# A change to a kernel

A Trainium2 kernel in raw Bass. Each change is traced through the code before it is run; then its result is given, and at the end why.

## The inputs

From the reference program:

~~~python
D_MODEL = 1024
BATCH = 1
SEQ = 256
DEPTH = 4
GRID_W = 64
CTX_LEN = 256
N_MIXERS = 3
EPS = 1e-6
NEG_INF = -1e30
ROPE_BASE = 10000.0
ADA_STD = 0.02
A_HEADS = 16
A_KV_HEADS = 4
A_HEAD_DIM = 64
A_WINDOW = 128
A_BLOCK = 128
A_WIDTH = A_HEADS * A_HEAD_DIM
A_KV_WIDTH = A_KV_HEADS * A_HEAD_DIM
A_IN = 2 * A_WIDTH + 2 * A_KV_WIDTH
B_HEADS = 8
B_NOPE = 128
B_ROPE = 64
B_VDIM = 128
B_Q_RANK = 256
B_KV_RANK = 128
B_BLOCK = 128
B_WIDTH = B_HEADS * B_VDIM
B_IN = B_Q_RANK + B_KV_RANK + B_ROPE + B_WIDTH
C_HEADS = 4
C_QK_DIM = 128
C_V_DIM = 256
C_QK_WIDTH = C_HEADS * C_QK_DIM
C_WIDTH = C_HEADS * C_V_DIM
C_CONV = 5
C_CHUNK = 128
C_IN = 2 * C_QK_WIDTH + 3 * C_WIDTH + 4 * C_HEADS
F_BIAS = 3.0
DEPTH_2 = 1
HEAD_DIM = 64
NSA_HEADS = 8
NSA_KV_GROUPS = 2
SWA_HEADS = 8
SWA_KV_GROUPS = 2
FOX_HEADS = 8
MIX_WIDTH = 8 * HEAD_DIM
N_BRANCH = 3
Q_BLOCK = 128
CMP_LEN = 32
CMP_STRIDE = 16
CMP_HIDDEN = 256
SLC_LEN = 64
SLC_TOPK = 8
NSA_WINDOW = 256
SWA_WINDOW = 128
def setup_inputs(seed=0):
    out = dict(first_inputs(seed))
    for name, value in second_inputs(seed + 1).items():
        if name != "x":
            out[name + "_2"] = value
    return out
def setup_inputs(seed=0):
    import zlib
    import numpy as np
    out = dict(_drawn_inputs(seed))
    spreads = {}
    factors = {'l0_sink': 8.0,
     'l1_g_qa': 3.462,
     'l3_sink': 8.0,
     'norm_mix_2': 3.319,
     'qk_gain_2': 5.247,
     'cmp_pos_2': 4.487,
     'sinks_2': 22.164,
     'conv_b_2': 6.197,
     'norm_ffn_2': 4.503}
    for name, (base, spread) in spreads.items():
        noise = np.random.default_rng([zlib.crc32(name.encode()), seed]).standard_normal(out[name].shape)
        drawn = base * np.exp(spread * noise) if base else spread * noise
        out[name] = jnp.asarray(drawn.astype(out[name].dtype))
    for name, factor in factors.items():
        out[name] = (out[name] * factor).astype(out[name].dtype)
    return out
~~~

## The kernel

This version passes the check below. Parts that the changes do not touch are left out, as marked.

~~~python
from contextlib import ExitStack
import numpy as np
import concourse.bass as bass
from concourse import mybir
F32 = mybir.dt.float32
ALU = mybir.AluOpType
ACT = mybir.ActivationFunctionType
AX_X = mybir.AxisListType.X
P = 128
D = 1024
DC = D // P
SEQ = 256
LT = SEQ // P
TILES = 2 * LT
HALF = 512
STRIP = 32
BLOCK = DC * HALF
# ... lines 18 to 27 left out
B_HEADS, B_NOPE, B_ROPE, B_V = 8, 128, 64, 128
B_QR, B_KVR = 256, 128
C_HEADS, C_QK, C_V, C_TAPS = 4, 128, 256, 5
HEADS2, DIM2 = 8, 64
N_CMP, CMP_LEN, CMP_STRIDE, CMP_HID = 15, 32, 16, 256
FF = 2816
FFC = FF // P
FIRST_ORDER = [0, 2, 1, 4, 3, 6, 5, 7]
# ... lines 36 to 41 stand in the diff
LOWEST = -3.0e38
KINDS = ("window", "latent", "mlstm", "window")
NEXT = (1, 2, 3, "s")
# ... lines 45 to 50 left out
def weight_blocks():
    blocks = []
    blocks += [(f"0 ada {i}", BLOCK) for i in range(EARLY)]
    for layer, kind in enumerate(KINDS):
# ... lines 55 to 62 left out
        else:
            blocks += [(f"{layer} v0", BLOCK), (f"{layer} gates", DC * 16)]
            blocks += [(f"{layer} {n}", BLOCK) for n in ("qk0", "qk1", "v1", "o0", "o1", "z0", "z1")]
        if kind != "window":
            blocks += [(f"{layer + 1} ada {i}", BLOCK) for i in range(EARLY)]
        if layer + 1 < len(KINDS):
            blocks += [(f"{layer} out0", BLOCK), (f"{layer + 1} ada 4", BLOCK), (f"{layer} out1", BLOCK), (f"{layer + 1} ada 5", BLOCK)]
# ... lines 70 to 77 stand in the diff
    return blocks
BLOCKS = weight_blocks()
BLOCK_AT = {name: i for i, (name, _) in enumerate(BLOCKS)}
WINDOW_QKV = [("q", 0)]
for _c in range(1, 8):
    WINDOW_QKV += [("q", _c), ("q rope", _c - 1)]
WINDOW_QKV += [("k", 0), ("q rope", 7), ("k", 1), ("k rope", 0), ("v", 0), ("k rope", 1), ("v", 1), ("v", 2), ("v", 3)]
# ... lines 85 to 96 stand in the diff
BRANCH_AT, BRANCH_END, _spent = [[] for _ in range(BRANCH_STEPS)], {}, 0.0
# ... lines 98 to 107 stand in the diff
    va = lambda n: ("va" * n)[:n]
    out = []
    for layer, kind in enumerate(KINDS):
        last = layer == len(KINDS) - 1
# ... lines 112 to 117 left out
        if kind == "window":
            owners = "".join("v" if what in ("q rope", "k rope") else "a" for what, _ in WINDOW_QKV)
# ... lines 120 to 141 left out
        for t in range(q_tiles):
            out += [(f"{layer} y1", "v")]
            if t:
                out += [(f"{NEXT[layer]} hT", "va")]
            elif not last:
                out += [(f"{layer + 1} ada9", "v")]
# ... lines 148 to 159 stand in the diff
STAGES = {}
OWNERS = ""
GROUP_STAGE = []
for _stage, _owners in group_stages():
    STAGES.setdefault(_stage, []).extend(range(len(OWNERS), len(OWNERS) + len(_owners)))
# ... lines 165 to 170 left out
BANK_OF, BEFORE, _holder = [], [], {}
# ... lines 172 to 176 left out
V_UPTO = [0]
# ... lines 178 to 180 left out
Z_CHUNKS = [h // 2 + 2 * e for h in QUAD_HEAD for e in range(2)]
# ... lines 182 to 184 left out
VECTORS = {}
_at = 0
for _n, _k in ([(f"{i} {n}", k) for i in range(len(KINDS)) for n, k in (("g_pre", 8), ("g_post", 8), ("b_ada", 24))]
               + [("0 sink", 16), ("3 sink", 16), ("g_qa", 2), ("g_kva", 1), ("conv", 40), ("b_gate", 16),
                  ("g_head", 8), ("norm_mix", 8), ("norm_ffn", 8), ("gain", 6), ("pos", 32), ("sinks2", 8),
                  ("forget", 8), ("ff_conv", 66), ("ff_bias", 22), ("cmp_mask", 30), ("cmp_any", 2)]):
# ... lines 191 to 195 left out
def groups_of(stage):
    return STAGES[stage]
def build(nc, dram, out):
    with ExitStack() as ctx:
        def sbuf(name, shape):
            return ctx.enter_context(nc.sbuf_tensor(name, shape, F32))
        sems = {}
        def flag(name):
            if name not in sems:
                sems[name] = ctx.enter_context(nc.semaphore(name.replace(" ", "_")))
            return sems[name]
# ... lines 207 to 209 left out
        strip_sum = sbuf("strip_sum", [P, STRIP])
# ... lines 211 to 231 left out
        X, XN, HT, QT, KT, V, Z, R = (region(i) for i in range(8))
# ... lines 233 to 236 left out
        hT, qT, kT = feats(HT), feats(QT), feats(KT)
        diag = XN[:, 0:2048].rearrange("p (r h n) -> p r h n", r=2, h=2)
        zT = feats(Z)
# ... lines 240 to 251 left out
        gate_logits, small_logits = probs_t[0:16, 1, :], probs_t[:, 1, 0:SEQ]
        hT2 = HT[:, 0:2048].rearrange("p (c t) -> p c t", c=DC)
        qk = region(3, 2)[:, 0:2 * 2432].rearrange("p (t n) -> p t n", t=LT)
        vv = KT[:, 768:768 + 2 * 1184].rearrange("p (t n) -> p t n", t=LT)
        qkT = region(5, 2)[:, 0:19 * SEQ].rearrange("p (c t) -> p c t", c=19)
# ... lines 257 to 264 left out
        merge = [[arena[:, 4096 * m + 2048 + D * t:4096 * m + 2048 + D * (t + 1)] for t in range(LT)]
                 for m in range(3)]
# ... lines 267 to 273 left out
        shifted = spare[:, 0:1024].rearrange("p (w g t) -> p w g t", w=2, g=2)
        windows = spare[:, 1024:2048].rearrange("p (w c s) -> p w c s", w=2, c=16)
        hid = KT[:, 3136:3136 + 512].rearrange("p (w n) -> p w n", w=2)
        hidT = KT[:, 3648:3648 + 120].rearrange("p (w k n) -> p w k n", w=2, k=2)
        kc = KT[0:30, 3768:3832]
        vc = KT[0:N_CMP, 3832:3960].rearrange("p (g d) -> p g d", g=2)
        kcT = KT[:, 3960:3975]
        small = probs.rearrange("p b n -> p (b n)")
        cscore = small[:, 0:240].rearrange("p (t h n) -> p t h n", t=LT, h=HEADS2)
# ... lines 283 to 290 left out
        vcol = lambda name: vec[:, VECTORS[name][0]:VECTORS[name][0] + VECTORS[name][1]]
        bank = [ctx.enter_context(nc.psum_tensor(f"bank{i}", [P, HALF], F32)) for i in range(8)]
# ... lines 293 to 296 left out
        made, saved_v, saved_a = flag("made"), flag("saved_by_vector"), flag("saved_by_scalar")
# ... lines 298 to 310 left out
        def wait_saved(eng, stage, upto_group=None):
            groups = groups_of(stage)
            by_v, by_a = saved_counts(groups[-1 if upto_group is None else upto_group - 1] + 1)
            if by_v:
                eng.wait_ge(saved_v, by_v)
            if by_a:
                eng.wait_ge(saved_a, by_a)
        def owner(g, who):
            return OWNERS[g] == who
        def rows(t):
            return slice(t * P, (t + 1) * P)
        attention = {}
        window, first_pair, n_pairs = {}, {}, 0
        for layer in (0, 3):
# ... lines 325 to 350 left out
        for kind in ("sliding", "forget", "selected"):
            for t in (1, 0):
                n = P * (t + 1)
                for q in range(2):
                    for part in ("selected", "window") if kind == "selected" else (kind,):
                        i = ("selected", "window", "sliding", "forget").index(part)
                        values = []
                        for j in range(2):
# ... lines 359 to 364 left out
                            branch_pairs.append(dict(
                                part=part, t=t, n=n, heads=heads, queries=qc, keys=kc_at,
# ... lines 367 to 370 left out
                        branch_quads.append(dict(
                            part=part, t=t, first=part != "window", last=part != "selected",
# ... lines 373 to 381 left out
        for t in range(TILES):
            for h in range(C_HEADS):
                for d in range(2):
                    if t >= LT:
                        seen = [s for s in range(LT, TILES) if (s <= t if d == 0 else s >= t)]
                        a, b = P * seen[0], P * (seen[-1] + 1)
                        mask = masks[:, 1, 0:2 * P][:, P * 2 - (b - a):] if d == 0 else masks[:, 2, 0:b - a]
                    else:
                        seen = [s for s in range(TILES) if s >= LT or (s <= t if d == 0 else s >= t)]
# ... lines 391 to 395 left out
        for layer, kind in enumerate(KINDS):
# ... lines 397 to 438 left out
        for layer in range(len(KINDS)):
            z_before[layer], y_before[layer] = tanhs_before, total
            total += 2 * (LT if layer == 3 else TILES)
            tanhs_before += DC
# ... lines 443 to 449 stand in the diff
                return [(qk[:, t, 2048:2432], ps[:, 0:384], None, None), (vv[:, t, 1024:1152], ps[:, 384:512], None, None)]
            return [(vv[:, t, HALF * (b - 5):HALF * (b - 4)], ps[:, :], None, None)]
        def turned_pair(gain):
            return lambda i, ps: [(hT2[:, 4 * (i % 2) + j, rows(i // 2)], ps[:, rows(j)],
                                   vcol(gain)[:, 4 * (i % 2) + j:4 * (i % 2) + j + 1], None) for j in range(4)]
        def turned_qk(i, ps):
# ... lines 456 to 463 left out
        def _(pe):
            mm = nc.tensor.matmul
            def begin(g):
                assert g == groups_begun[0], (g, groups_begun, GROUP_STAGE[g])
                groups_begun[0] += 1
                return free_bank(g)
            def free_bank(g):
                if BEFORE[g] is not None:
                    by_v, by_a = saved_counts(BEFORE[g] + 1)
                    if owner(BEFORE[g], "v"):
                        pe.wait_ge(saved_v, by_v)
                    else:
                        pe.wait_ge(saved_a, by_a)
                return bank[BANK_OF[g]]
# ... lines 478 to 487 left out
            def weights_done():
                block_free_at.append(groups_begun[0])
            def turn_group(g, sources):
                ps = begin(g)
                at = 0
                for src in sources:
                    k, m = src.shape
                    last = nc.tensor.transpose(ps[0:m, at:at + k], src, ident[0:k, 0:k])
                    at += k
                last.then_inc(made, 1)
            def by_chunk(w, width, a, b):
                return lambda k: w[:, k * width + a:k * width + b]
            def token_major(groups, name, src, tiles, chunks=DC, width=HALF, a=0, b=HALF):
                w = by_chunk(weights(name), width, a, b)
                for g, t in zip(groups, tiles):
                    last = project(g, [(src[:, k, rows(t)], w(k)) for k in range(chunks)])
                return last
# ... lines 505 to 552 left out
            def merge_products(j, chunks):
                g = STAGES["s m"][j - 1] if j else STAGES["s m0"][0]
                if chunks[0] == 0:
                    begin(g)
                w = weights(f"s m{j // 2}")
                for k in chunks:
                    last = mm(bank[BANK_OF[g]][:, :], hT2[:, k, rows(j % 2)], w[:, k * HALF:(k + 1) * HALF],
                              start=(k == 0), stop=(k == DC - 1))
                if chunks[-1] == DC - 1:
                    last.then_inc(made, 1)
                    if j % 2:
                        weights_done()
            def strips(g, pairs, n):
# ... lines 566 to 569 left out
                last.then_inc(made, 1)
            def cumulated():
# ... lines 572 to 575 left out
                mm(ps[:, 8:16], upto, logf[:, 1, :], start=False, stop=True).then_inc(made, 1)
            def cumulated_turn():
                wait_saved(pe, "s cum")
# ... lines 579 to 582 left out
                last.then_inc(made, 1)
# ... lines 584 to 588 left out
            def hidden_turn(w):
                wait_saved(pe, "s hid", w + 1)
                ps = begin(STAGES["s hidT"][w])
                for k in range(2):
                    last = mm(ps[:, 30 * k:30 * k + 30], hid[:, w, rows(k)], strip_sum[:, 0:30], start=True, stop=True)
# ... lines 594 to 600 stand in the diff
                for g in range(2):
                    for k in range(2):
                        last = mm(ps[0:N_CMP, DIM2 * (g + 1):DIM2 * (g + 2)], hidT[:, 1, k, N_CMP * g:N_CMP * (g + 1)],
# ... lines 604 to 618 stand in the diff
                turn_group(STAGES["s pT"][i], [cscore[:, t, 4 * (i % 2) + j, :] for j in range(4)])
            def branch_products(i):
                m, half, t = branch_of[i]
                pe.wait_ge(b_saved, 8 * (BRANCH_ORDER.index(m) + 1))
                w = weights(f"s branch{m}")
# ... lines 624 to 627 left out
            def branch_step(i):
                for name, k in BRANCH_AT[i]:
# ... lines 630 to 633 left out
                    elif name == "cumT":
                        cumulated_turn()
                    elif name == "hid":
# ... lines 637 to 649 stand in the diff
                        branch_products(k)
            def modulation_blocks(layer, which):
                for i in which:
                    modulation_products(layer, i, range(DC))
# ... lines 654 to 658 left out
            def turn_tile(stage, t, before):
                pe.wait_ge(flag("normed"), before + t + 1)
                for half in range(2):
                    turn_group(groups_of(stage)[2 * t + half], [xn[:, t, rows(4 * half + j)] for j in range(4)])
            def wait_tile(stage, t):
                wait_saved(pe, stage, 2 * t + 2)
# ... lines 665 to 707 left out
            def attend_branches():
                n, groups_before = len(branch_pairs), groups_begun[0]
                def scores(i):
# ... lines 711 to 720 left out
                    for e in range(2):
                        at = slice(64 * e, 64 * e + 64)
# ... lines 723 to 800 left out
                        for s, tile in enumerate(q["tiles"]):
# ... lines 802 to 804 left out
                                          start=(s == 0), stop=(s == len(q["tiles"]) - 1))
# ... lines 806 to 897 left out
            for layer, kind in enumerate(KINDS):
# ... lines 899 to 931 left out
                elif kind == "latent":
# ... lines 933 to 958 left out
                    groups = list(groups_of(f"{layer} v"))
# ... lines 960 to 965 left out
                else:
# ... lines 967 to 987 left out
                    groups = groups_of(f"{layer} o")
# ... lines 989 to 1001 left out
                    last.then_inc(made, 1)
                    wait_saved(pe, f"{layer} cum")
# ... lines 1004 to 1014 left out
                output_projection(layer, tiles)
            pe.wait_ge(flag("table_in"), 16)
# ... lines 1017 to 1040 stand in the diff
            pe.wait_ge(flag("qk_normed"), LT)
            for i, g in enumerate(groups_of("s qkT")):
# ... lines 1043 to 1048 stand in the diff
            for i in range(8, 11):
                branch_products(i)
            turn_merged = lambda t: [turn_group(STAGES["s yT"][2 * t + half], [merged[:, t, rows(4 * half + j)] for j in range(4)])
# ... lines 1052 to 1055 left out
            groups = groups_of("s out")
            for t in range(LT):
                wait_tile("s yT", t)
                for half in range(2):
                    token_major([groups[2 * t + half]], f"s out{half}", mergedT, [t])
                    if (t, half) == (0, 0):
                        pe.wait_ge(flag("merged_ready"), 2)
                        turn_merged(1)
                    if (t, half) == (1, 0):
# ... lines 1065 to 1073 stand in the diff
                                  start=(k == 0), stop=(k == DC - 1))
# ... lines 1075 to 1083 stand in the diff
                if f % 2:
                    weights_done()
            late = FFC - FFC % 4
            for f in range(late):
                w = weights(f"s down{f // 4}")
                pe.wait_ge(saved_v, V_UPTO[groups[f] + 1])
# ... lines 1090 to 1096 left out
            for t in range(LT):
                for half in range(2):
                    for f in range(late, FFC):
                        pe.wait_ge(saved_v, V_UPTO[groups[f] + 1])
# ... lines 1101 to 1104 left out
        def _(dve):
# ... lines 1106 to 1113 left out
            def wait_made(g):
                dve.wait_ge(made, g + 1)
                return bank[BANK_OF[g]]
            def save(stage, outputs, part=None):
                for i, g in enumerate(groups_of(stage)):
                    if not owner(g, "v") or (part is not None and i not in part):
                        continue
                    ps = wait_made(g)
                    for dst, src, by, plus in outputs(i, ps):
                        if by is None:
                            last = vec_op.tensor_copy(dst, src)
                        elif plus is None:
                            last = vec_op.tensor_scalar(dst, src, by, None, ALU.mult)
                        else:
                            last = vec_op.tensor_scalar(dst, src, by, plus, ALU.mult, ALU.add)
                    last.then_inc(saved_v, 1)
            def save_modulation(layer, i):
# ... lines 1131 to 1133 left out
                else:
                    at = slice(4 * (i // 2), 4 * (i // 2) + 4)
# ... lines 1136 to 1176 left out
            def save_tile(layer, t):
                if layer == 4:
                    save("s hT", turned_pair("norm_mix"), range(2 * t, 2 * t + 2))
                else:
                    save(f"{layer} hT", modulated(layer), range(2 * t, 2 * t + 2))
# ... lines 1182 to 1189 left out
            def gate_values(layer, tiles, a=0, b=None):
                for i in range(a, 2 * tiles if b is None else b):
                    ps = wait_made(z_group(layer, i))
                    dve.wait_ge(flag("z_tanh"), z_before[layer] + i + 1)
                    at = z[:, i % tiles, HALF * (i // tiles):HALF * (i // tiles + 1)]
                    vec_op.scalar_tensor_tensor(at, at, 1.0, ps[:, :], ALU.add, ALU.mult).then_inc(saved_v, 1)
            def gate_feature_values(layer, tiles, i):
                ps, n = wait_made(z_group(layer, i)), P * tiles
                dve.wait_ge(flag("z_tanh"), z_before[layer] + i + 1)
                at = zT[:, Z_CHUNKS[i], 0:n]
# ... lines 1200 to 1235 left out
            def attend(key):
# ... lines 1237 to 1260 left out
                for i in range(n + OUT_LAG):
                    beside_step(key, i)
                    if i < n:
                        row_maximum(i)
                    if i >= OUT_LAG:
# ... lines 1266 to 1277 stand in the diff
                    for k in range(2):
                        last = vec_op.tensor_tensor(windows[:, w, 8 * a:8 * a + 8, N_CMP * k:N_CMP * (k + 1)], src[:, :, k, :],
                                                    pos[:, :, 0, :].broadcast_to([P, 8, N_CMP]), ALU.add)
                last.then_inc(flag("windows_ready"), 1)
            def save_cumulated():
                ps = wait_made(STAGES["s cum"][0])
                vec_op.tensor_scalar(gsum[:, 0:LT, :], ps[:, 0:16].rearrange("p (t n) -> p t n", t=LT), -1.0, None, ALU.mult)\
                    .then_inc(saved_v, 1)
            def save_cumulated_turn():
# ... lines 1287 to 1290 left out
                dve.wait_ge(saved_v, V_UPTO[g + 1])
# ... lines 1292 to 1294 left out
            def save_compressed():
                ps = wait_made(STAGES["s cmp"][0])
                vec_op.tensor_copy(kc, ps[0:30, 0:DIM2])
                vec_op.tensor_copy(vc[:, :, :], ps[0:N_CMP, DIM2:3 * DIM2].rearrange("p (g d) -> p g d", g=2)).then_inc(saved_v, 1)
# ... lines 1299 to 1301 left out
            def save_compressed_keys():
                gain = vcol("gain")
# ... lines 1304 to 1318 stand in the diff
                for t in (1, 0):
                    step(vec_op.tensor_reduce(cstat[:, t, 0, :], cscore[:, t], AX_X, ALU.max))
                settle()
                for t in (1, 0):
                    vec_op.tensor_tensor(cscore[:, t], cscore[:, t], cstat[:, t, 0, :].unsqueeze(2).broadcast_to([P, HEADS2, N_CMP]),
                                         ALU.subtract).then_inc(flag("cshift_ready"), 1)
# ... lines 1325 to 1339 left out
            def save_compressed_turn(i):
                ps = wait_made(STAGES["s pT"][i])
                vec_op.tensor_copy(pcT[:, 1 - i // 2, 4 * (i % 2):4 * (i % 2) + 4, :], ps[0:N_CMP, :].rearrange("p (h t) -> p h t", h=4))\
                    .then_inc(saved_v, 1)
            def save_branch(i):
                (m, half, t), g = branch_of[i], STAGES["s branch"][i]
                cols = slice(HALF * half, HALF * (half + 1))
# ... lines 1347 to 1350 left out
                vec_op.scalar_tensor_tensor(dst, merge[m][t][:, cols], 1.0, ps[:, :], ALU.add, ALU.mult).then_inc(saved_v, 1)
                if m != BRANCH_ORDER[0]:
                    dve.wait_ge(saved_v, V_UPTO[g + 1])
# ... lines 1354 to 1360 left out
            def branch_step(i):
                for name, k in BRANCH_END.get(i, ()):
                    if name == "cum":
                        save_cumulated()
                    elif name == "cumT":
                        save_cumulated_turn()
                    elif name == "cmp":
                        save_compressed()
# ... lines 1369 to 1377 stand in the diff
                        save_branch(k)
                if i == STEP_OF["cumT", 0] + 2:
                    dve.wait_ge(flag("branch_tanh"), 1)
                    step(vec_op.tensor_scalar(gates2[:, :, 0:24], gates2[:, :, 0:24], 0.5, 0.5, ALU.mult, ALU.add))
# ... lines 1382 to 1388 stand in the diff
                def row_maximum(i):
                    q, slot, s = branch_pairs[i], 2 * (i % PAIRS), 2 * i % SLOTS
# ... lines 1391 to 1394 left out
                    for e in range(2):
                        dve.wait_ge(b_scores, 2 * i + e + 1)
                        h = q["heads"][e]
                        vec_op.tensor_tensor_reduce(
                            branch_rows[:, slot + e, 0:q["n"]], score_bank[e][:, 0:q["n"]],
                            q["masks"][e], -1.0, neg_sink[:, h:h + 1] if q["part"] == "sliding" else -LOWEST,
                            ALU.add, ALU.min, stat[:, 0, s + e:s + e + 1]).then_inc(b_max, 1)
# ... lines 1402 to 1424 left out
            def mlstm(layer):
# ... lines 1426 to 1455 left out
                cum = ps[:, 0:32].rearrange("p (t n) -> p t n", t=TILES)
# ... lines 1457 to 1514 left out
                def normalise_head(j):
                    t, h = j // C_HEADS, j % C_HEADS
                    dve.wait_ge(flag("roots_done"), root_at[f"{layer} head {j}"])
                    cols = slice(C_V * h, C_V * (h + 1))
# ... lines 1519 to 1538 left out
            def residual(layer, tiles):
                groups = y_groups(layer)
                def gated(i):
                    half, t = i // tiles, i % tiles
                    ps = wait_made(groups[i])
                    dve.wait_ge(flag("y_squared"), y_before[layer] + i + 1)
                    cols = slice(HALF * half, HALF * (half + 1))
                    vec_op.tensor_tensor(y[:, t, cols], ps[:, :], gate_rows[:, t // LT, cols], ALU.mult).then_inc(saved_v, 1)
                for t in range(tiles):
                    gated(t)
                if layer < 3:
# ... lines 1550 to 1560 stand in the diff
                    if layer < 3 and t == tiles - 1:
                        save_modulation(layer + 1, 10)
                    normalise(f"{NEXT[layer]} pre", t)
# ... lines 1564 to 1635 left out
            vec_op.tensor_tensor(rev, ps[0:16, 0:384], rev_mask, ALU.add).then_inc(saved_v, 1)
# ... lines 1637 to 1645 left out
            vec_op.tensor_scalar(half_gain[:, 8:11], gain.rearrange("p (a b) -> p a b", b=2)[:, :, 0],
                                 float(DIM2) ** -0.5, None, ALU.mult).then_inc(flag("gains_ready"), 1)
# ... lines 1648 to 1654 left out
            ps = wait_made(STAGES["s small"][0])
            vec_op.tensor_copy(gates2[:, :, :], ps[:, 0:64].rearrange("p (t n) -> p t n", t=LT)).then_inc(saved_v, 1)
            dve.wait_ge(saved_v, V_UPTO[STAGES["s small"][0] + 1])
            step(vec_op.tensor_tensor(gsum[:, 0:LT, :], gates2[:, :, 24:32],
# ... lines 1659 to 1674 stand in the diff
            for i in range(8, 11):
                save_branch(i)
            save("s yT", turned_merged, range(0, 2))
            save_branch(11)
            for i, g in enumerate(groups_of("s out")):
                t, half = i // 2, i % 2
                cols = slice(HALF * half, HALF * (half + 1))
                ps = wait_made(g)
                vec_op.tensor_tensor(x[:, t, cols], x[:, t, cols], ps[:, :], ALU.add).then_inc(saved_v, 1)
# ... lines 1684 to 1703 left out
            for t in range(LT):
                for half in range(2):
                    cols = slice(HALF * half, HALF * (half + 1))
# ... lines 1707 to 1709 left out
        def _(sc):
            act_op = nc.scalar.activation
            def wait_made(g):
                sc.wait_ge(made, g + 1)
                return bank[BANK_OF[g]]
            def save(stage, outputs, part=None):
                for i, g in enumerate(groups_of(stage)):
                    if not owner(g, "a") or (part is not None and i not in part):
                        continue
                    ps = wait_made(g)
                    for dst, src, by, plus in outputs(i, ps):
                        if by is None:
                            last = act_op(dst, src, ACT.Copy)
                        else:
                            last = act_op(dst, src, ACT.Identity, bias=0.0 if plus is None else plus, scale=by)
                    last.then_inc(saved_a, 1)
# ... lines 1726 to 1733 left out
            def save_tile(layer, t):
                if layer == 4:
                    save("s hT", turned_pair("norm_mix"), range(2 * t, 2 * t + 2))
                else:
                    save(f"{layer} hT", modulated(layer), range(2 * t, 2 * t + 2))
            def gate_tanh(layer, tiles, a=0, b=None):
                for i in range(a, 2 * tiles if b is None else b):
                    ps = wait_made(z_group(layer, i))
                    at = z[:, i % tiles, HALF * (i // tiles):HALF * (i // tiles + 1)]
# ... lines 1743 to 1796 left out
            def attend_branches():
# ... lines 1798 to 1805 left out
                def save_turned(i):
# ... lines 1807 to 1810 left out
                    act_op(branch_turned[:, i % PAIRS, 0:w], turned_bank[i % 2][:, 0:w], ACT.Copy).then_inc(b_tsaved, 1)
                for i in range(n + QUAD_OUT):
                    if i == STEP_OF["cumT", 0] + 1:
# ... lines 1814 to 1820 stand in the diff
                    if QUAD_TURN <= i < n + QUAD_TURN:
                        save_turned(i - QUAD_TURN)
                    branch_step(i)
            def save_merge(j):
                ps = wait_made(STAGES["s m"][j - 1] if j else STAGES["s m0"][0])
                t, c = j % 2, j // 2
                act_op(merge[c // 2][t][:, HALF * (c % 2):HALF * (c % 2 + 1)], ps[:, :], ACT.Tanh, scale=0.5).then_inc(saved_a, 1)
            def save_hidden(w):
                ps = wait_made(STAGES["s hid"][w])
                act_op(hid[:, w, :], ps[:, 0:CMP_HID], ACT.Copy).then_inc(saved_a, 1)
            def save_hidden_turn(w):
                ps = wait_made(STAGES["s hidT"][w])
                act_op(hidT[:, w], ps[:, 0:60].rearrange("p (k n) -> p k n", k=2), ACT.Gelu_apprx_tanh).then_inc(saved_a, 1)
            def forget_rows_below():
                wait_saved(sc, "s cumT")
# ... lines 1836 to 1838 left out
            def square_compressed():
                wait_saved(sc, "s cmp")
                act_op(hid[0:30, 0, 0:DIM2], kc, ACT.Square, accum_out=sq[0:30, 76:77]).then_inc(flag("kc_squared"), 1)
            def compressed_exponentials():
                for at, t in enumerate((1, 0)):
                    sc.wait_ge(flag("cshift_ready"), at + 1)
                    act_op(cscore[:, t], cscore[:, t], ACT.Exp).then_inc(flag("cexp_ready"), 1)
            def save_compressed_turn(i):
                ps = wait_made(STAGES["s pT"][i])
                act_op(pcT[:, 1 - i // 2, 4 * (i % 2):4 * (i % 2) + 4, :], ps[0:N_CMP, :].rearrange("p (h t) -> p h t", h=4), ACT.Copy)\
                    .then_inc(saved_a, 1)
# ... lines 1850 to 1859 left out
            def softplus(target, logits, value):
                sc.wait_ge(flag("forget_ready"), value)
                at = flag("softplus_step")
# ... lines 1863 to 1947 left out
            for layer, kind in enumerate(KINDS):
# ... lines 1949 to 1967 left out
                elif kind == "latent":
                    for t, g in enumerate(groups_of(f"{layer} down")):
# ... lines 1970 to 1974 left out
                        act_op(down[:, t, :], ps[:, 0:384], ACT.Copy).then_inc(saved_a, 1)
# ... lines 1976 to 1990 left out
            def square_qk(t):
                act_op(squares[t][0], qk[:, t, 0:2048], ACT.Square)
                act_op(squares[t][1], qk[:, t, 2048:2432], ACT.Square).then_inc(flag("qk_squared"), 1)
# ... lines 1994 to 1996 left out
            for t in range(LT):
                square_qk(t)
# ... lines 1999 to 2010 stand in the diff
                sc.wait_ge(saved_v, V_UPTO[STAGES["s out"][2 * t + 1] + 1])
                square_x(t)
# ... lines 2013 to 2015 left out
            for f in range(FFC):
                sc.wait_ge(flag("ff_pre_ready"), f + 1)
                if f >= 2:
                    sc.wait_ge(saved_v, V_UPTO[STAGES["s ff"][f - 2] + 1])
                act_op(ff_act[:, f % 2, :], ff_pre[:, f % 2, :], ACT.Gelu_apprx_tanh).then_inc(flag("ff_gelu"), 1)
# ... lines 2021 to 2136 left out
    for layer, kind in enumerate(KINDS):
# ... lines 2138 to 2163 left out
    at, cols = 0, {}
# ... lines 2165 to 2167 left out
        cols[n] = w_in[:, at:at + k]
# ... lines 2169 to 2185 left out
        at = slice(2 * P * i, 2 * P * (i + 1))
# ... lines 2187 to 2196 left out
    for layer in range(len(KINDS)):
# ... lines 2198 to 2273 left out
~~~

## The check

Each version is built for the chip and then run in the instruction-level simulator with its race detector on. The run must end, and the outputs must be finite and agree with the reference within bounds. A version can fail by a data race, a semaphore race, a deadlock, NaN or inf, wrong values, a read of memory that it has not written, or a refusal by the build. The simulator fills memory that was never written with NaN and refuses most reads of bytes that still belong to an earlier tile. The race detector takes semaphore waits and drains, with what follows from them, as order. Queue order serves between TensorE's matmuls and transposes, except in the row-tile case below; on another engine it does not order a compute instruction's write after an earlier compute instruction's read, whatever the distance. It also counts as data races, when nothing orders them, two engines on one PSUM bank and 32-partition quadrant, reads included; two matmuls from different row tiles of one tiling mode into one bank and quadrant; and two Pool instructions in which different Q7 cores both read or both write the same 16 partitions, the cores being counted from each operand's start partition. A wait on an engine's compute instruction covers its earlier compute instructions. Most reads of SBUF or PSUM bytes last written under another tensor's name are refused, padding included.

## Change 1, to the kernel above

~~~diff
--- before.py
+++ after.py
@@ -36,6 +36,8 @@
 BUCKETS = 32
 BRANCH_ORDER = (1, 2, 0)
 BEFORE_BRANCHES = 5
+SC_PARTS = 8
+P_ORDER = [(0, 0), (1, 0), (0, 1), (1, 1)] + [(b, t) for b in range(2, 7) for t in range(2)]
 EARLY = 4
 EPS = 1e-6
 NEG = -1e30
@@ -70,8 +72,8 @@
         else:
             blocks += [(f"{layer} out0", BLOCK), (f"{layer} out1", BLOCK)]
     blocks += [(f"s p{i}", BLOCK) for i in range(6)] + [("s small", DC * 32), ("s p6", BLOCK)]
-    blocks += [("s cmp_k", BLOCK), ("s m0", BLOCK), ("s cmp_v", BLOCK), ("s cmp_w2", 4 * DIM2)]
-    blocks += [(f"s m{i}", BLOCK) for i in range(1, 6)]
+    blocks += [("s m0", BLOCK), ("s cmp_k", BLOCK), ("s cmp_v", BLOCK), ("s m1", BLOCK), ("s cmp_w2", 4 * DIM2)]
+    blocks += [(f"s m{i}", BLOCK) for i in range(2, 6)]
     blocks += [(f"s branch{i}", BLOCK) for i in BRANCH_ORDER] + [("s out0", BLOCK), ("s out1", BLOCK)]
     blocks += [(f"s ff{i}", BLOCK) for i in range(FFC // 2)]
     blocks += [(f"s down{i}", D * min(4, FFC - 4 * i)) for i in range((FFC + 3) // 4)]
@@ -85,12 +87,17 @@
 LATENT_Q = [entry for _c in range(4) for entry in (("rope", _c), ("nope", 2 * _c), ("nope", 2 * _c + 1), ("turned", _c))]
 QK_TURNS = [(4, 5), (6, 7), (18,), (8, 9), (10, 11), (12, 13), (14, 15), (0, 1), (2, 3), (16, 17)]
 def branch_items():
-    merge = lambda j: [("m", (j, k), 0.87) for k in range(DC)]
-    items = [("cum", 0, 1.1), ("hid", 0, 1.8)] + merge(1) + [("cumT", 0, 1.2), ("hid", 1, 1.8), ("hidT", 0, 0.3)] + merge(2)
-    items += [("hidT", 1, 0.3), ("cmp", 0, 1.0)] + merge(3) + [("cmpT", 0, 0.2)] + merge(4) + [("sc", 0, 1.0), ("sc", 1, 1.0)] + merge(5)
-    items += [("pT", 0, 0.6), ("pT", 1, 0.6)] + merge(6) + [("pT", 2, 0.6), ("pT", 3, 0.6)]
-    for j in range(7, 12):
-        items += merge(j)
+    merge = lambda j, a=0, b=DC: [("m", (j, k), 0.87) for k in range(a, b)]
+    items = [("cum", 0, 1.1), ("hid", 0, 1.9), ("cumT", 0, 1.2), ("hid", 1, 1.9), ("hidT", 0, 0.3)] + merge(2)
+    items += [("hidT", 1, 0.3), ("cmp begin", 0, 0.0)] + merge(3, 0, 4) + [("cmp", 0, 1.0)] + merge(3, 4)
+    items += merge(4) + [("cmpT", 0, 0.2)]
+    items += merge(5)
+    for k in range(DC):
+        items += [("sc", (0, k), 0.5)] + merge(6, k, k + 1)
+    items += [("pT", 0, 0.6)] + merge(7, 0, 4) + merge(7, 4)
+    for i in range(1, 4):
+        items += [("pT", i, 0.6)] + merge(7 + i)
+    items += merge(11)
     return items + [("br", i, 3.5) for i in range(8)]
 BRANCH_PAIRS = 32
 BRANCH_STEPS = BRANCH_PAIRS + QUAD_OUT
@@ -98,10 +105,10 @@
 _items = branch_items()
 _total = sum(_c for _, _, _c in _items)
 for _name, _k, _c in _items:
-    _step = int(BRANCH_STEPS * _spent / _total)
+    _step = BRANCH_STEPS - 1 if (_name, _k) == ("br", 7) else int(BRANCH_STEPS * _spent / _total)
     BRANCH_AT[_step].append((_name, _k))
-    if _name != "m" or _k[1] == DC - 1:
-        BRANCH_END.setdefault(_step, []).append((_name, _k[0] if _name == "m" else _k))
+    if _name not in ("m", "sc") or _k[1] == (DC - 1 if _name == "m" else SC_PARTS - 1):
+        BRANCH_END.setdefault(_step, []).append((_name, _k[0] if _name in ("m", "sc") else _k))
     _spent += _c
 STEP_OF = {_item: _step for _step, _ended in BRANCH_END.items() for _item in _ended}
 def group_stages():
@@ -148,12 +155,13 @@
         if not last:
             out += [(f"{layer + 1} ada10", "v")]
     out += [("s rev", "v"), ("s p", "v"), ("s hT", "va"), ("s p", va(14)[1:12]), ("s small logits", "v"), ("s p", "v"), ("s small", "v"),
-            ("s zT", "vv"), ("s p", "a"), ("s qkT", va(BEFORE_BRANCHES)), ("s m0", "a"), ("s qkT", "av" * 3)]
-    out[-1] = ("s qkT", va(10)[BEFORE_BRANCHES:])
-    owners = dict(cum="v", hid="a", cumT="v", hidT="a", cmp="v", cmpT="v", sc="v", pT="va", m="a", br="v")
+            ("s zT", "va"), ("s p", "a"), ("s qkT", va(BEFORE_BRANCHES)), ("s m0", "a"), ("s qkT", va(10)[BEFORE_BRANCHES:]), ("s m", "a")]
+    owners = {"cum": "v", "hid": "a", "cumT": "v", "hidT": "a", "cmp begin": "v", "cmpT": "v", "sc": "v", "pT": "va", "m": "a", "br": "v"}
     for name, k, _ in branch_items():
-        if name != "m" or k[1] == 0:
-            out += [("s branch" if name == "br" else f"s {name}", owners[name][(k if name == "pT" else 0) % len(owners[name])])]
+        if name == "cmp" or (name in ("m", "sc") and k[1]):
+            continue
+        stage = "s branch" if name == "br" else "s cmp" if name == "cmp begin" else f"s {name}"
+        out += [(stage, owners[name][(k if name == "pT" else 0) % len(owners[name])])]
     out += [("s branch", "v" * 3), ("s yT", "va"), ("s branch", "v"), ("s out", "v"), ("s yT", "va"), ("s out", "vv"), ("s h2T", "va"),
             ("s out", "v"), ("s h2T", "va"), ("s ff", "v" * FFC)]
     return out
@@ -443,7 +451,7 @@
         def rank_gain(i):
             return vcol("g_qa")[:, i:i + 1] if i < 2 else vcol("g_kva")
         def second_inputs(i, ps):
-            b, t = i // 2, i % 2
+            b, t = P_ORDER[i]
             if b < 4:
                 return [(qk[:, t, HALF * b:HALF * (b + 1)], ps[:, :], None, None)]
             if b == 4:
@@ -594,7 +602,7 @@
                 last.then_inc(made, 1)
             def compressed():
                 wait_saved(pe, "s hidT")
-                ps = begin(STAGES["s cmp"][0])
+                ps = bank[BANK_OF[STAGES["s cmp"][0]]]
                 w = weights("s cmp_w2")[:, 0:4 * DIM2].rearrange("p (w k d) -> p w k d", w=2, k=2)
                 for k in range(2):
                     mm(ps[0:30, 0:DIM2], hidT[:, 0, k, :], w[:, 0, k, :], start=(k == 0), stop=(k == 1))
@@ -604,15 +612,18 @@
                                   w[:, 1, k, :], start=(k == 0), stop=(k == 1))
                 last.then_inc(made, 1)
                 weights_done()
-            def compressed_scores(g):
-                wait_saved(pe, "s cmpT")
-                wait_saved(pe, "s qkT")
-                ps, at = begin(STAGES["s sc"][g]), slice(64 * g, 64 * g + 64)
-                for t in range(LT):
-                    for h in range(4):
-                        a = N_CMP * (4 * t + h)
-                        last = mm(ps[:, a:a + N_CMP], qkT[at, h, rows(t)], kcT[at, :], start=True, stop=True)
-                last.then_inc(made, 1)
+            def compressed_scores(part):
+                if part == 0:
+                    wait_saved(pe, "s cmpT")
+                    wait_saved(pe, "s qkT")
+                    begin(STAGES["s sc"][0])
+                g, at = part // 4, slice(64 * (part // 4), 64 * (part // 4) + 64)
+                for h in (part % 4,):
+                    for t in range(LT):
+                        a = N_CMP * (8 * g + 4 * t + h)
+                        last = mm(bank[BANK_OF[STAGES["s sc"][0]]][:, a:a + N_CMP], qkT[at, h, rows(t)], kcT[at, :], start=True, stop=True)
+                if part == SC_PARTS - 1:
+                    last.then_inc(made, 1)
             def compressed_turn(i):
                 t = 1 - i // 2
                 pe.wait_ge(flag("cprobs_ready"), i // 2 + 1)
@@ -637,13 +648,15 @@
                         hidden_products(k)
                     elif name == "hidT":
                         hidden_turn(k)
+                    elif name == "cmp begin":
+                        begin(STAGES["s cmp"][0])
                     elif name == "cmp":
                         compressed()
                     elif name == "cmpT":
                         pe.wait_ge(flag("kc_ready"), 1)
                         turn_group(STAGES["s cmpT"][0], [kc])
                     elif name == "sc":
-                        compressed_scores(k)
+                        compressed_scores(k[1])
                     elif name == "pT":
                         compressed_turn(k)
                     else:
@@ -1017,24 +1030,24 @@
             pe.wait_ge(flag("rev_in"), 32)
             project(STAGES["s rev"][0], [(table[:, :], rev_hot)])
             groups = groups_of("s p")
-            for i in range(7):
-                for t in range(LT):
-                    if i == 0:
-                        wait_tile("s hT", t)
-                    token_major([groups[2 * i + t]], f"s p{i}", hT2, [t])
-                    if i == 0 and t == 0:
-                        turn_tile("s hT", 1, 4 * 4)
-                    if i == 6 and t == 0:
-                        wait_saved(pe, "s p", 12)
-                        pe.wait_ge(saved_v, V_UPTO[STAGES["s small logits"][0] + 1])
-                        ps = begin(STAGES["s small"][0])
-                        for r in range(LT):
-                            last = mm(ps[:, 32 * r:32 * r + 32], small_logits[:, rows(r)], strip_sum[:, :], start=True, stop=True)
-                        last.then_inc(made, 1)
-                        for g, c0 in zip(groups_of("s zT"), (1024, 384)):
-                            turn_group(g, [vv[:, r, c0:c0 + P] for r in range(LT)])
-                weights_done()
-                if i == 5:
+            for at, (i, t) in enumerate(P_ORDER):
+                if i == 0:
+                    wait_tile("s hT", t)
+                token_major([groups[at]], f"s p{i}", hT2, [t])
+                if t:
+                    weights_done()
+                if (i, t) == (0, 0):
+                    turn_tile("s hT", 1, 4 * 4)
+                if (i, t) == (6, 0):
+                    wait_saved(pe, "s p", 12)
+                    pe.wait_ge(saved_v, V_UPTO[STAGES["s small logits"][0] + 1])
+                    ps = begin(STAGES["s small"][0])
+                    for r in range(LT):
+                        last = mm(ps[:, 32 * r:32 * r + 32], small_logits[:, rows(r)], strip_sum[:, :], start=True, stop=True)
+                    last.then_inc(made, 1)
+                    for g, c0 in zip(groups_of("s zT"), (1024, 384)):
+                        turn_group(g, [vv[:, r, c0:c0 + P] for r in range(LT)])
+                if (i, t) == (5, 1):
                     w = weights("s small")
                     strips(STAGES["s small logits"][0], [(w[:, 32 * k:32 * k + 32], hT2[:, k, :]) for k in range(DC)], SEQ)
                     weights_done()
@@ -1043,6 +1056,7 @@
                 if i == BEFORE_BRANCHES:
                     merge_products(0, range(DC))
                 turn_group(g, [qk[:, t, rows(c)] for c in QK_TURNS[i] for t in range(LT)])
+            merge_products(1, range(DC))
             wait_saved(pe, "s p")
             wait_saved(pe, "s qkT", 3)
             attend_branches()
@@ -1065,9 +1079,9 @@
                         turn_tile("s h2T", 0, 4 * 4 + LT)
             weights_done()
             weights_done()
-            def gated_products(f, ps, cols):
+            def gated_products(f, ps, cols, parts=range(2)):
                 w = weights(f"s ff{f // 2}")
-                for part in range(2):
+                for part in parts:
                     for k in range(DC):
                         a = k * HALF + SEQ * part + P * (f % 2)
                         last = mm(ps[:, SEQ * part + cols.start:SEQ * part + cols.stop], w[:, a:a + P], hT2[:, k, cols],
@@ -1075,9 +1089,10 @@
                 return last
             groups = groups_of("s ff")
             wait_tile("s h2T", 0)
-            for f in range(2):
-                gated_products(f, free_bank(groups[f]), rows(0))
+            gated_products(0, free_bank(groups[0]), rows(0))
+            gated_products(1, free_bank(groups[1]), rows(0), (0,))
             turn_tile("s h2T", 1, 4 * 4 + LT)
+            gated_products(1, bank[BANK_OF[groups[1]]], rows(0), (1,))
             wait_tile("s h2T", 1)
             for f, g in enumerate(groups):
                 gated_products(f, begin(g), rows(1) if f < 2 else slice(0, SEQ)).then_inc(made, 1)
@@ -1266,12 +1281,7 @@
                         save_output(i - OUT_LAG)
                 dve.wait_ge(o_saved, u0 + n)
             def save_windows(w):
-                ps = wait_made(STAGES["s zT"][w])
-                for k in range(2):
-                    vec_op.tensor_copy(shifted[0:64, w, k, :], ps[64 * k:64 * k + 64, 0:SEQ])
-                    last = vec_op.tensor_copy(shifted[64:128, w, k, 0:SEQ - 1], ps[64 * k:64 * k + 64, 1:SEQ])
-                last.then_inc(saved_v, 1)
-                dve.wait_ge(saved_v, V_UPTO[STAGES["s zT"][w] + 1])
+                wait_saved(dve, "s zT", w + 1)
                 for a in range(2):
                     src = shifted[:, w, :, 16 * a:16 * a + 240].rearrange("p g (n c r) -> p c g n r", n=N_CMP, c=8)[:, :, :, :, 0]
                     pos = vcol("pos")[:, 16 * w + 8 * a:16 * w + 8 * a + 8].unsqueeze(2).unsqueeze(3)
@@ -1304,15 +1314,17 @@
                 ps = wait_made(STAGES["s cmpT"][0])
                 vec_op.tensor_scalar(kcT[0:64, :], ps[0:64, 0:N_CMP], gain[0:64, 1:2], None, ALU.mult)
                 vec_op.tensor_scalar(kcT[64:128, :], ps[0:64, N_CMP:2 * N_CMP], gain[0:64, 1:2], None, ALU.mult).then_inc(saved_v, 1)
-            def save_compressed_scores(g):
-                ps = wait_made(STAGES["s sc"][g])
-                for t in range(LT):
-                    seen = vcol("cmp_mask")[:, N_CMP * t:N_CMP * (t + 1)].unsqueeze(1).broadcast_to([P, 4, N_CMP])
-                    last = vec_op.tensor_tensor(cscore[:, t, 4 * g:4 * g + 4], ps[:, 60 * t:60 * t + 60].rearrange("p (h n) -> p h n", h=4),
-                                                seen, ALU.add)
+            def save_compressed_scores():
+                ps = wait_made(STAGES["s sc"][0])
+                for g in range(2):
+                    for t in range(LT):
+                        seen = vcol("cmp_mask")[:, N_CMP * t:N_CMP * (t + 1)].unsqueeze(1).broadcast_to([P, 4, N_CMP])
+                        a = N_CMP * (8 * g + 4 * t)
+                        last = vec_op.tensor_tensor(cscore[:, t, 4 * g:4 * g + 4], ps[:, a:a + 60].rearrange("p (h n) -> p h n", h=4),
+                                                    seen, ALU.add)
                 last.then_inc(saved_v, 1)
             def compressed_maxima():
-                dve.wait_ge(saved_v, V_UPTO[STAGES["s sc"][1] + 1])
+                dve.wait_ge(saved_v, V_UPTO[STAGES["s sc"][0] + 1])
                 step(vec_op.tensor_tensor(cscore[:, 1], cscore[:, 1], bias[:, 0:HEADS2, 31:SEQ:CMP_STRIDE], ALU.add))
                 step(vec_op.tensor_tensor(cscore[:, 0, :, 0:7], cscore[:, 0, :, 0:7], bias[:, 0:HEADS2, 159:SEQ:CMP_STRIDE], ALU.add))
                 settle()
@@ -1369,9 +1381,8 @@
                     elif name == "cmpT":
                         save_compressed_keys()
                     elif name == "sc":
-                        save_compressed_scores(k)
-                        if k:
-                            compressed_maxima()
+                        save_compressed_scores()
+                        compressed_maxima()
                     elif name == "pT" and k % 2 == 0:
                         save_compressed_turn(k)
                     elif name == "br":
@@ -1382,7 +1393,7 @@
                     settle()
                 if i == STEP_OF["cmp", 0] + 1:
                     normalise_compressed()
-                if i == STEP_OF["sc", 1] + 1:
+                if i == STEP_OF["sc", 0] + 1:
                     compressed_probs()
             def attend_branches():
                 n = len(branch_pairs)
@@ -1550,11 +1561,13 @@
                     save_modulation(layer + 1, 8)
                 for t in range(tiles):
                     gated(tiles + t)
+                    if layer == 3 and t:
+                        save_tile(layer + 1, t - 1)
                     dve.wait_ge(flag("roots_done"), root_at[f"{layer} post {t}"])
                     dve.wait_ge(saved_v, V_UPTO[groups[tiles + t] + 1])
                     vec_op.scalar_tensor_tensor(x[:, t, :], y[:, t, :], rstd[:, 4 + 2 * t:5 + 2 * t], x[:, t, :],
                                                 ALU.mult, ALU.add).then_inc(flag("x_done"), 1)
-                    if t:
+                    if t and layer < 3:
                         save_tile(layer + 1, t - 1)
                     elif layer < 3:
                         save_modulation(layer + 1, 9)
@@ -1659,16 +1672,22 @@
                                       vcol("forget").unsqueeze(1).broadcast_to([P, LT, 8]), ALU.add))
             settle()
             start_log_forget(gsum[:, 0:LT, :], logf[:, 0:LT, :])
-            for w in range(2):
-                save_windows(w)
             dve.wait_ge(flag("roots_done"), root_at["s qk"])
             for t in range(LT):
                 heads = qk[:, t, :].rearrange("p (h d) -> p h d", d=DIM2)
                 vec_op.tensor_tensor(heads, heads, rstd[:, 38 * t:38 * t + 38].unsqueeze(2).broadcast_to([P, 38, DIM2]),
                                      ALU.mult).then_inc(flag("qk_normed"), 1)
+            ps = wait_made(STAGES["s zT"][0])
+            for k in range(2):
+                vec_op.tensor_copy(shifted[0:64, 0, k, :], ps[64 * k:64 * k + 64, 0:SEQ])
+                last = vec_op.tensor_copy(shifted[64:128, 0, k, 0:SEQ - 1], ps[64 * k:64 * k + 64, 1:SEQ])
+            last.then_inc(saved_v, 1)
             finish_log_forget(negf[:, 0:LT, :], logf[:, 0:LT, :], 2)
             dve.wait_ge(flag("gains_ready"), 1)
-            save("s qkT", turned_qk)
+            save("s qkT", turned_qk, range(0, BEFORE_BRANCHES))
+            for w in range(2):
+                save_windows(w)
+            save("s qkT", turned_qk, range(BEFORE_BRANCHES, 10))
             dve.wait_ge(flag("bias_in"), 16)
             settle()
             attend_branches()
@@ -1814,7 +1833,7 @@
                         forget_rows_below()
                     if i == STEP_OF["cmp", 0] + 1:
                         square_compressed()
-                    if i == STEP_OF["sc", 1] + 1:
+                    if i == STEP_OF["sc", 0] + 1:
                         compressed_exponentials()
                     if i < n:
                         exponentials(i)
@@ -1999,12 +2018,18 @@
             save("s p", second_inputs, range(10, 12))
             softplus(negf[:, 0:LT, :], gsum[:, 0:LT, :], 2)
             act_op(gates2[:, :, 0:24], gates2[:, :, 0:24], ACT.Tanh, scale=0.5).then_inc(flag("branch_tanh"), 1)
+            ps = wait_made(STAGES["s zT"][1])
+            for k in range(2):
+                act_op(shifted[0:64, 1, k, :], ps[64 * k:64 * k + 64, 0:SEQ], ACT.Copy)
+                last = act_op(shifted[64:128, 1, k, 0:SEQ - 1], ps[64 * k:64 * k + 64, 1:SEQ], ACT.Copy)
+            last.then_inc(saved_a, 1)
             save("s p", second_inputs, range(12, 14))
             sc.wait_ge(flag("gains_ready"), 1)
             save("s qkT", turned_qk, range(0, BEFORE_BRANCHES))
             sc.wait_ge(flag("qk_sums"), LT)
             save_merge(0)
             save("s qkT", turned_qk, range(BEFORE_BRANCHES, 10))
+            save_merge(1)
             attend_branches()
             save("s yT", turned_merged)
             for t in range(LT):
~~~

### Trace

1. The hunks in order:
 - Constants `SC_PARTS = 8` and `P_ORDER` (14 pairs).
 - Block order becomes m0, cmp_k, cmp_v, m1, cmp_w2, m2 and so on.
 - `branch_items`: a `cmp begin` item, eight `sc` parts, m1 removed, pT moved.
 - Step table: `br 7` goes to the last step, and `sc` ends at part 7.
 - Group stages: the second `s zT` goes to "a", a leading `s m`, and a single `s sc`.
 - `second_inputs` uses `P_ORDER`.
 - `compressed` no longer begins its group; `compressed_scores` fills one bank in parts.
 - PE `s p` loop, `merge_products(1)`, and split `gated_products`.
 - DVE: `save_windows`, a single score save, an earlier `save_tile` in layer 3, reordered qkT saves.
 - ACT: copies zT[1] and saves merge 1.

2. `P_ORDER`. Its indices are 0=(0,0), 1=(1,0), 2=(0,1), 3=(1,1), 4=(2,0), ..., 9=(4,1), 11=(5,1), 12=(6,0), 13=(6,1). `second_inputs` and the PE loop both decode through the same list. Tile 1 is first used at index 2, where `if i == 0: wait_tile("s hT", t)` waits. `turn_tile` runs after index 0, matching the stages: one "v", then `s hT`. `weights_done` comes at (0,1) then (1,1), so p0 and p1 are freed in block order. At (5,1) p5 is freed before small. The groups small logits, p12, small, zT, zT, p13 come in the listed order. qk is complete by index 9, as before. This closes.

3. Weight order. m0 is consumed by merges 0 and 1, both before attention, then cmp_k, cmp_v and m1. Question: `compressed()` calls `weights_done()` between merge 3's chunks 3 and 4, while m1 is still being read. Does the append that stands for m1 free it early? The value appended is `groups_begun[0]`. By then `cmp begin` and merge 3's chunk 0 have both begun groups, so the count includes merge 3's group. Merge 3 raises `made` only at chunk 7. If the loader waits for `made` at that count (its lines are left out), m1 is safe. The append after merge 3 then stands for cmp_w2, with the same count.

4. Group order. Each `begin` asserts its index. The stage list gives cum, hid, cumT, hid, hidT, m2, hidT, cmp, m3, m4, cmpT, m5, sc, m6, pT, m7, and so on, and PE begins them identically. `made` rises in that order too: cmp ends before m3's chunk 7, and sc part 7 precedes m6 chunk 7. `STAGES["s m"][j - 1]` gives m1 index 0 and m2 index 1, with the merges running in ascending order to m11. Two groups are now open at once: cmp with m3, and sc with m6. That needs two banks in the branch rotation. `BANK_OF` is left out, so the count cannot be settled.

5. Scores in one bank. Columns `N_CMP * (8 * g + 4 * t + h)` reach 15*15+15 = 240, below 512. DVE reads 60 columns from 15*(8g+4t), the same layout. Every product is start and stop, so clearing bits loses no sum. Question: parts 0-3 use partitions 0:64 and parts 4-7 use 64:128, two row tiles writing one bank in all quadrants. Is that a race? The PSUM page of the Trainium skill warns that different row tiles may not write one bank together. Between part 3 and part 4 the list places `merge(6, 3, 4)`, a product with 128 rows in another tiling mode. Queue order puts part 3 before it and part 4 after it, because it spans both row tiles, so the two are ordered through it. Within a half all row tiles are equal. This is a narrow closing, since it rests on that chain.

6. Step timing. The costs total 111.9 (merges 69.6, br 28, the rest 14.3). `sc` part 7 starts at 45.33 and pT 0 at 46.70. Question: does PE wait in pT 0 for something DVE makes only later? `compressed_turn` waits for `cprobs_ready`, made by `compressed_probs()` at step `STEP_OF["sc", 0] + 1`. With S steps, part 7 falls at 0.405S and pT 0 at 0.417S. S=34 gives 13 and 14, S=35 gives 14 and 14, S=36 gives 14 and 15, S=38 gives 15 and 15. `QUAD_OUT` is left out, so S is unknown. With a gap of one, PE waits for DVE's work of its own step. With equal steps PE waits one DVE step ahead, which cycles only if DVE first needs later PE products. The order in PE's loop is left out as well. This remains open. cumT at 3.0 is close behind cum, but PE waits there only for the DVE save of cum.

7. cmpT at 28.58 is about 11 units after cmp at 17.14, several steps, so `kc_ready` (DVE at cmp+1) comes first. `br 7` moved to the last step only delays it; `BRANCH_END` is keyed by the same step.

8. zT split. The v order on DVE is small, zT[0], qkT; on ACT it is p11, zT[1], p13, qkT, m0, qkT, m1. The code saves in those orders. DVE saves zT[0] after `qk_normed`. PE needs p13 and qkT before that bank could return, and `qk_normed` is raised first, so this part shows no cycle. `save_windows(1)` waits through `wait_saved(dve, "s zT", 2)`, which includes `saved_a`. ACT raises it before any qkT save, needing only softplus and `made`.

9. ACT operands. `act_op(shifted[64:128, 1, k, 0:SEQ - 1], ps[64 * k:64 * k + 64, 1:SEQ], ACT.Copy)` reads fp32 PSUM and writes SBUF at quadrant starts, both allowed to ScalarE. The two halves write disjoint partitions. Column 255 of the upper half is unwritten, but the window view takes only even columns, up to 254. Earlier users of `spare` on DVE precede the softplus waits that ACT has passed.

10. Residual, layer 3. The stages list y1 and then `s hT` for t=1. The new code does `gated(3)` and then `save_tile(4, 0)`, the same order. `normalise` for tile 0 ran in the previous trip, so PE's turn can proceed. The later wait on `V_UPTO` for y1 is still met.

11. Split gated products. f=1 runs part 0, the turn of tile 1, then part 1 into `bank[BANK_OF[groups[1]]]`, already claimed by `free_bank`. The part columns are disjoint, and part 0's sums are finished before part 1's start clears bits. The later `begin` for f=0 and f=1 uses rows(1) columns. `merge_products(1)` writes merge[0][1] through ACT after the `qk_sums` wait.

12. Weighing. No certain fault follows from the printed lines. The riskiest new access is the second row tile's scores into the first's bank, closed by the full-height merge product between part 3 and part 4. Next comes a possible hang at pT 0 or with two open groups, which rests on left-out constants. The forecast is a pass, with moderate confidence.

Verdict before the run: it passes the check (chance of passing: 61 in 100).

### Result

The version failed with a data race.

~~~text
PsumBankConflict: PSUM bank conflict (core 0): PE WRITE(bank0) and the earlier PE WRITE(bank0) both use PSUM bank 0, partitions 0-31, and nothing orders them: the earlier instruction is PE instruction #3113 and engine PE is only synchronized with PE instructions through #3086. PSUM collision: two Tensor Engine matmuls from different row tiles (stationary operands at SBUF partitions 0 and 64, tiling mode 64x128) write the same PSUM bank quadrant (partitions 0-127 and 0-127) without ordering. The PE array runs different row tiles of one tiling mode concurrently; on trn2 this is NRT error 1004 (PSUM_COLLISION) at 4 or more fp32 columns per matmul and silently wrong sums at 1-2 columns.
Prior Instruction I-4496 :  PE Matmult out=[dt.float32@bank0_set+105:[[512, 128], [1, 15]]] in=[dt.float32@arena_set+20344:[[32768, 64], [1, 15]], dt.float32@arena_set+21376:[[32768, 64], [1, 128]]] start_tensor_calc=True stop_tensor_calc=True tile_size=(64, 128) tile_position=(0, 0) 
Current Instruction I-4499 :  PE Matmult out=[dt.float32@bank0_set+120:[[512, 128], [1, 15]]] in=[dt.float32@arena_set+2117496:[[32768, 64], [1, 15]], dt.float32@arena_set+2117632:[[32768, 64], [1, 128]]] start_tensor_calc=True stop_tensor_calc=True tile_size=(64, 128) tile_position=(64, 0) 
~~~

## Trying a fix

The earlier write, at bank0 offset 105 = 15*(8*0+4*1+3), is the last product of part 3, from partition 0. The current one, at 120 = 15*(8*1), opens part 4 from partition 64. Both run in mode 64x128 on one bank. The change merged the two `sc` groups into one bank; chunk 3 of merge 6 between them supplies no order, so PE is synchronised only through #3086, not #3113. Part 3 needs a completion increment that part 4 awaits; this keeps the single bank.
A hang waits behind it: pT 0 starts 1.37 units after part 7, under one step, so DVE's loop over `BRANCH_END` would wait for pT 0 before `compressed_probs()`, which likely raises `cprobs_ready`. Moving pT 0 behind merge 7 mends this.

~~~diff
--- before.py
+++ after.py
@@ -95,5 +95,5 @@
     for k in range(DC):
         items += [("sc", (0, k), 0.5)] + merge(6, k, k + 1)
-    items += [("pT", 0, 0.6)] + merge(7, 0, 4) + merge(7, 4)
+    items += merge(7) + [("pT", 0, 0.6)]
     for i in range(1, 4):
         items += [("pT", i, 0.6)] + merge(7 + i)
@@ -618,4 +618,6 @@
                     wait_saved(pe, "s qkT")
                     begin(STAGES["s sc"][0])
+                if part == SC_PARTS // 2:
+                    pe.wait_ge(flag("sc_half"), 1)
                 g, at = part // 4, slice(64 * (part // 4), 64 * (part // 4) + 64)
                 for h in (part % 4,):
@@ -623,4 +625,6 @@
                         a = N_CMP * (8 * g + 4 * t + h)
                         last = mm(bank[BANK_OF[STAGES["s sc"][0]]][:, a:a + N_CMP], qkT[at, h, rows(t)], kcT[at, :], start=True, stop=True)
+                if part == SC_PARTS // 2 - 1:
+                    last.then_inc(flag("sc_half"), 1)
                 if part == SC_PARTS - 1:
                     last.then_inc(made, 1)
~~~

The wait on part 3's own completion covers all first-half scores, and its increment precedes it in PE order, so it cannot hang. Behind merge 7, pT 0 starts 8.33 of 111.9 units after part 7, at least two steps for 32 or more steps, so `compressed_probs()` comes first. Group order follows the same list. Risks are one more semaphore, the rotated banks and left-out waits; a hidden fault elsewhere is possible, but a pass is likelier. Chance of passing: 73 in 100.

The patched version passed the check.

The run confirms that the completion wait between parts 3 and 4 cures the race, keeping one bank and the parts interleaved with merge 6; the patched version was not run on a chip. It gives up the change's early place for pT 0. Moving pT 0 was never tested alone, and the hang behind it guesses at left-out lines for `cprobs_ready`.

## Why change 1 failed

The deciding rule is the check's: queue order serves on TensorE, except between two matmuls from different row tiles of one tiling mode into one bank and quadrant. The PSUM page of the Trainium skill agrees, leaving synchronization between row tiles to software. Disjoint columns do not help. Before the change, `begin(STAGES["s sc"][g])` gave each key group its own PSUM group, so the two row tiles never filled one group's bank together.

On a chip, adjacent matmuls of this kind, 15 columns wide, would raise error 1004. Here `merge(6, 3, 4)`, a full-height product, sits between them, and whether it orders them on the chip is not settled here. Harm is therefore unclear; not run.

The trace in hindsight. Step 5 found the right pair and then closed it wrongly: "Queue order puts part 3 before it and part 4 after it, because it spans both row tiles, so the two are ordered through it." The check's rule gives no such chain. The step cited the page's warning and then reasoned past it with an intervening matmul into another bank, although the only waits in `compressed_scores` stand under `if part == 0`. Step 12 repeated that closing for what it called the riskiest new access, and forecast a pass.

Step 6 left a hang open, and its sums recount correctly: 111.9 in total, part 7 from 45.33, pT 0 from 46.70. It took equal steps as the only danger. The printed `branch_step` of DVE runs its `BRANCH_END` items, the save of pT 0 among them, before the `compressed_probs()` of the same step, so a gap of one step would hang too, if `cprobs_ready` is raised only there, in lines left out. The failing run stopped at the race, and the patched version moves pT 0 behind merge 7, so neither run settles this for the failing version. The patched version kept the two open groups of step 4 and ran to its end with them.

To carry over. When matmuls from different row tiles of one tiling mode (here operands at SBUF partitions 0 and 64) write one PSUM bank and quadrant, look for an order between them that rests on completion, such as a semaphore wait on the last matmul of the first row tile. The check does not count an intervening full-height matmul as that order.
